# A change to a kernel

A Trainium2 kernel in raw Bass. Each change is traced through the code before it is run; then its result is given, and at the end why.

## The inputs

From the reference program:

~~~python
D_MODEL = 1024
BATCH = 1
SEQ = 512
DEPTH = 1
HGRN_EXPAND = 128
HGRN_WIDTH = D_MODEL
HGRN_HEADS = HGRN_WIDTH // HGRN_EXPAND
HGRN_HEAD_V = HGRN_WIDTH // HGRN_HEADS
HGRN_CHUNK = 16
POOL_WINDOWS = (2, 4, 8, 16)
POOL_GROUPS = len(POOL_WINDOWS)
POOL_WIDTH = D_MODEL
POOL_GROUP_DIM = POOL_WIDTH // POOL_GROUPS
D_FF = 4 * D_MODEL
IN_COLS = 4 * HGRN_WIDTH + POOL_WIDTH + 2 * D_MODEL
DEEPNORM_ALPHA = (2.0 * DEPTH) ** 0.25
DEEPNORM_BETA = (8.0 * DEPTH) ** -0.25
LN_EPS = 1e-5
RMS_EPS = 1e-6
DEPTH_2 = 2
HEAD_DIM = 64
FOX_HEADS = 8
RET_HEADS = 8
FOX_WIDTH = FOX_HEADS * HEAD_DIM
RET_WIDTH = RET_HEADS * HEAD_DIM
EVEN_MIX_WIDTH = FOX_WIDTH + RET_WIDTH
FOX_Q_BLOCK = 128
RET_CHUNK = 128
EVEN_SIZES = (FOX_WIDTH, FOX_WIDTH, FOX_WIDTH, FOX_HEADS, RET_WIDTH, RET_WIDTH, RET_WIDTH, EVEN_MIX_WIDTH)
EVEN_IN = sum(EVEN_SIZES)
EVEN_SPLITS = tuple(int(v) for v in np.cumsum(EVEN_SIZES)[:-1])
NSA_HEADS = 16
NSA_KV_GROUPS = 4
N_BRANCH = 3
CMP_BLOCK = 32
def setup_inputs(seed=0):
    out = dict(first_inputs(seed))
    for name, value in second_inputs(seed + 1).items():
        if name != "x":
            out[name + "_2"] = value
    return out
def setup_inputs(seed=0):
    import zlib
    import numpy as np
    out = dict(_drawn_inputs(seed))
    spreads = {}
    factors = {'lb_logits': 5.079,
     'hgrn_norm_g': 6.294,
     'pool_scale': 3.667,
     'even_b_f_2': 41.875,
     'even_gn_g_2': 2.906,
     'odd_norm_g_2': 3.447,
     'odd_b_gate_2': 7.003,
     'odd_pe_k_2': 8.0,
     'odd_pe_v_2': 3.591}
    for name, (base, spread) in spreads.items():
        noise = np.random.default_rng([zlib.crc32(name.encode()), seed]).standard_normal(out[name].shape)
        drawn = base * np.exp(spread * noise) if base else spread * noise
        out[name] = __import__('jax').numpy.asarray(drawn.astype(out[name].dtype))
    for name, factor in factors.items():
        out[name] = (out[name] * factor).astype(out[name].dtype)
    return out
~~~

## The kernel

This version passes the check below. Parts that the changes do not touch are left out, as marked.

~~~python
from contextlib import ExitStack
import numpy as np
import concourse.bass as bass
from concourse import mybir
F32 = mybir.dt.float32
U32 = mybir.dt.uint32
F16 = mybir.dt.float16
ALU = mybir.AluOpType
ACT = mybir.ActivationFunctionType
AX_X = mybir.AxisListType.X
RMAX = bass.bass_isa.ReduceOp.max
P = 128
SEQ = 512
DM = 1024
TT = SEQ // P
KC = DM // P
SLOTW = 256
NSLOT = 3
NHIGH = 2
# ... lines 20 to 25 left out
HD = 64
NH = 16
NG = 4
NC = 31
LN_EPS = 1e-5
RMS_EPS = 1e-6
GN_EPS = 1e-5
ALPHA = 2.0 ** 0.25
# ... lines 34 to 50 left out
    tok = (np.arange(TT)[None, :] * P + p[:, None])[:, :, None]
# ... lines 52 to 60 left out
    c["eps"] = np.tile(np.array([LN_EPS, RMS_EPS, GN_EPS, 1.0], np.float32), (P, 1))
    lg = np.log(1.0 - 2.0 ** (-5.0 - np.arange(8)))
    pos = np.arange(SEQ)
    up = np.exp(lg[:, None] * pos[None, :])
    dn = np.exp(-lg[:, None] * pos[None, :]) * HD ** -0.5
# ... lines 66 to 75 left out
def build(nc, a, out):
# ... lines 77 to 79 left out
    with ctx:
        def sb(name, shape, dt=F32):
# ... lines 82 to 84 left out
        wring = sb("wring", [P, NSLOT, KC, SLOTW])
        whigh = sb("whigh", [P, NHIGH, KC, SLOTW], F16)
        xT = sb("xT", [P, KC, SEQ])
        slab = [sb(f"slab{i}", [P, 8, SEQ]) for i in range(6)]
        side = sb("side", [P, 18, SEQ])
        res = side[:, 0:8, :].rearrange("p (t h) n -> p t (h n)", t=TT)
        scr = sb("scr", [P, 6, SEQ])
        ident = sb("ident", [P, P])
# ... lines 93 to 107 left out
        eps = sb("eps", [P, 4])
        stat = sb("stat", [P, TT, 20])
# ... lines 110 to 116 left out
        hbias = sb("hbias", [P, 4])
        ps = [ctx.enter_context(nc.psum_tensor(f"bank{i}", [P, SEQ], F32)) for i in range(8)]
# ... lines 119 to 130 stand in the diff
        stream.append(("wp", a["w_pool"][0].rearrange("g (k p) d -> p (g k) d", p=P), SLOTW, 8))
        add("f", W, 1024, 1024)
# ... lines 133 to 166 left out
        SPLIT = {"pool", "gb", "f", "q", "v", "og", "ga", "wa", "up0", "up1", "up2", "up3", "qf", "kf", "vf", "fl", "qr",
                 "kr", "vr", "ze", "kc", "vc", "ks", "kw", "vs", "vw", "gl", "qo", "zo"}
        split_slots = [i for i, (key, *_) in enumerate(stream) if key in SPLIT]
        NSPLIT = len(split_slots)
        wexp = sb("wexp", [P, NSPLIT])
        wsc = sb("wsc", [P, NSPLIT])
        winv = sb("winv", [P, NSPLIT])
        INPUTS = ("tr0", "gated", "ln1", "rms_e", "rms_o")
        xexp = sb("xexp", [P, 8])
        xsc = sb("xsc", [P, 8])
# ... lines 177 to 186 left out
        def slot_at(key, slot):
            return [i for i, (k, *_) in enumerate(stream) if k == key][slot]
        def split_index(key, slot=0):
# ... lines 190 to 202 left out
        w_in = [sem(f"w_in{j}") for j in range(NSLOT)]
        x_in = [sem(f"x_in{t}") for t in range(TT)]
        act_chain = sem("act_chain")
        dve_chain = sem("dve_chain")
        S = {}
        mm_done, act_read, dve_read = sem("mm_done"), sem("act_read"), sem("dve_read")
        mlp = [(f"{x}{b}", n) for b in range(4) for x, n in (("up", 8), ("dn", 16))]
        counted = {}
        for s, kind, stages in (
            (mm_done, "_mm", [("tr0", 8), ("pool", 8), ("gb", 8), ("wp", 8), ("f", 8), ("q", 8), ("v", 16), ("wa", 8), ("o1", 16), ("ln1", 8), *mlp, ("rms_e", 8), ("qf", 4), ("kf", 4),
                              ("vf", 8), ("fl", 1), ("qr", 4), ("kr", 4), ("vr", 8), ("ze", 8), ("oe", 16), ("rms_o", 8),
                              ("kc", 2), ("vc", 2), ("ck", 2), ("cv", 2), ("cmp", 2), ("ks", 2), ("kw", 2), ("vs", 4),
                              ("vw", 4), ("gl", 4), ("qo", 8), ("zo", 8), ("oo", 16)]),
            (act_read, "_ev", [("pool", 8), ("gb", 8), ("f", 8), ("v", 16),
                               *[x for x in mlp if x[0][0] == "u"], ("qf", 4), ("kf", 4), ("vf", 8), ("fl", 1),
                               ("vr", 8), ("kc", 2), ("vc", 2), ("cmp", 2), ("ks", 2), ("kw", 2), ("vs", 4),
                               ("vw", 4), ("qo", 8)]),
            (dve_read, "_ev", [("tr0", 8), ("wp", 8), ("q", 8), ("wa", 8), ("o1", 16), ("ln1", 8),
                               *[x for x in mlp if x[0][0] == "d"], ("rms_e", 8), ("qr", 4),
                               ("kr", 4), ("ze", 8), ("oe", 16), ("rms_o", 8), ("gl", 4), ("zo", 8), ("oo", 16)]),
        ):
            n = 0
            for stage, results in stages:
                counted[stage + kind] = (s, n)
                n += results
        def s_(name):
            if name in counted:
                return counted[name][0]
            if name not in S:
                S[name] = sem(name)
            return S[name]
        def n_(name, n):
            return n + (counted[name][1] if name in counted else 0)
        def counter():
            counts = {}
            def own(s):
                counts[s] = counts.get(s, 0) + 1
                return counts[s]
# ... lines 241 to 260 left out
        gain = {
            "ln1": (scr[:, 2:4, :], a["ln1_g"]), "ln1_b": (scr[:, 4:6, :], a["ln1_b"]),
            "ln2": (scr[:, 2:4, :], a["ln2_g"]), "ln2_b": (scr[:, 4:6, :], a["ln2_b"]),
            "rms_e": (slab[1][:, 0:2, :], a["even_norm_g_2"]), "rms_o": (slab[0][:, 0:2, :], a["odd_norm_g_2"]),
            "rms_f": (bytok(slab[4])[:, 2:4, 512:DM], a["final_g_2"].rearrange("(o n) -> o n", o=1)),
        }
        pooledT, mixT, kT, qT, vslab, gateT = slab
        xhalves = halves(xT[:, :, :])
# ... lines 269 to 271 left out
        normed = bytok(slab[5])
# ... lines 273 to 288 left out
        w2 = [side[:, 10, 128 * i:128 * i + 128].rearrange("p (k n) -> p k n", k=2) for i in (0, 1)]
# ... lines 290 to 310 left out
        FOX, NSA = Att("fox", 8, 1), Att("nsa", NH, 2)
        SCR_S = 4
        TPB = ps[3:6]
# ... lines 314 to 377 left out
        def _(pe):
            at = [0]
            def slot(key):
                i = at[0]
                assert stream[i][0] == key, (stream[i][0], key)
                at[0] += 1
                if key in SPLIT:
                    n = split_slots.index(i)
                    pe.wait_ge(s_("w_low"), n + 1)
                    return whigh[:, n % NHIGH, :, :], low_of(i)
                pe.wait_ge(w_in[i % NSLOT], 16 * (i // NSLOT + 1))
                return wring[:, i % NSLOT, :, :]
            def feat_tile(name, w, wcol, src, bank, width=P):
                (wh, wl), (xh, xl) = w, src
                for k in range(KC):
                    pe.matmul(bank, wh[:, k, wcol:wcol + width], xh[:, k, :], start=k == 0, stop=False)
# ... lines 394 to 406 stand in the diff
                    for t in range(TT):
# ... lines 408 to 437 stand in the diff
                Q = [qT[:, h, :]] + [side[:, 9 * b + 5 + i, :] for i in range(4)]
                for i in range(6):
                    r = 6 * h + i
                    if r >= 4:
                        h0, i0 = divmod(r - 4, 6)
# ... lines 443 to 446 left out
                    bank = SA[r % 4]
                    pe.wait_ge(s_("hg_lv"), 6 * h + min(i + 1, 5) + (i >= 4))
                    if i < 4:
                        kk, qq = (kT[:, h, :], Q[0]) if i == 0 else (K[i - 1], Q[i - 1])
                        for j in range(TT):
                            mm = pe.matmul(bank[:, j * P:(j + 1) * P], kk[:, j * P:(j + 1) * P],
                                           qq[:, j * P:(j + 1) * P], start=True, stop=True)
                    elif i == 4:
                        pe.matmul(bank[:, 0:P], K[3][:, 0:P], Q[3][:, P:2 * P], start=True, stop=True)
                        pe.matmul(bank[:, P:3 * P], K[4][:, 0:P], Q[4][:, 2 * P:4 * P], start=True, stop=True)
                        mm = pe.matmul(bank[:, 3 * P:4 * P], K[3][:, 2 * P:3 * P], Q[3][:, 3 * P:4 * P],
# ... lines 458 to 579 left out
            def compressed_attention():
                for g in range(NG + 1):
                    if g < NG:
                        if g >= 2:
                            pe.wait_ge(s_("cs_ev"), 4 * (g - 1))
                        for hg in range(4):
                            h = 4 * g + hg
                            r = h % 2 * HD
                            for t in range(TT):
                                c = (hg // 2 * TT + t) * NC
                                mm = pe.matmul(SA[2 * (g % 2) + hg % 2][:, c:c + NC], NSA.q(h, t), kcmp[r:r + HD, g * NC:(g + 1) * NC],
                                               start=True, stop=True)
                        mm.then_inc(s_("cs_mm"), 1)
                    if g >= 1:
                        pe.wait_ge(s_("cs_p"), g)
                        for hg in range(4):
# ... lines 596 to 598 left out
                            for t in range(TT):
                                c = (hg * TT + t) * NC
# ... lines 601 to 607 stand in the diff
            feat("gb", 8, xhalves, SB)
            pe.wait_ge(s_("pool_ev"), n_("pool_ev", 8))
            w = slot("wp")
            for m in range(8):
# ... lines 612 to 614 left out
                for k in range(2):
                    mm = pe.matmul(SA[m % 4][:, :], w[:, m // 2 * 2 + k, m % 2 * P:(m % 2 + 1) * P],
# ... lines 617 to 647 left out
            pe.wait_ge(s_("gated"), 8)
# ... lines 649 to 671 stand in the diff
            w = slot("fl")
            pe.wait_ge(s_("kf_ev"), n_("kf_ev", 4))
            feat_tile("fl", w, 0, xhalves, SA[0][0:8, :], width=8)
            pe.wait_ge(s_("vf_ev"), n_("vf_ev", 8))
            feat("qr", 4, xhalves, SB)
# ... lines 677 to 687 left out
            pe.wait_ge(s_("fox_y"), 4)
# ... lines 689 to 699 stand in the diff
            feat("ks", 2, xhalves, SA)
            feat("kw", 2, xhalves, SB)
            pe.wait_ge(s_("ks_ev"), n_("ks_ev", 2))
            tok("vs", 1, xhalves, SA)
# ... lines 704 to 716 left out
            pe.wait_ge(s_("kw_ev"), n_("kw_ev", 2))
# ... lines 718 to 724 stand in the diff
            own = counter()
            def ev(name, n, dst, func=ACT.Copy, bank=None, **kw):
# ... lines 727 to 737 stand in the diff
                                   scale=xsc[:, c:c + 1]).then_inc(s_("x_high"), 1)
            def high(i):
                if i < len(stream) and stream[i][0] in SPLIT:
                    n, m = split_slots.index(i), stream[i][2]
                    if n >= NHIGH:
                        key, _, _, results = stream[split_slots[n - NHIGH]]
                        act.wait_ge(s_(key + "_mm"), n_(key + "_mm", results))
                    act.wait_ge(s_("w_scale"), n + 1)
                    act.activation(whigh[:, n % NHIGH, :, 0:m], wring[:, i % NSLOT, :, 0:m], ACT.Copy,
                                   scale=wsc[:, n:n + 1]).then_inc(s_("w_high"), 1)
            def period(key, slot=0):
                high(slot_at(key, slot) + 1)
            def rstd(name, kind, t):
                act.wait_ge(s_(name + "_v"), n_(name + "_v", t + 1))
                v = stat[:, t, 16:17]
                e, sc = (0, 1.0) if kind == "ln" else (1, 1.0 / DM)
                act.activation(v, v, ACT.Ln, bias=eps[:, e:e + 1], scale=sc).then_inc(act_chain, 1)
# ... lines 755 to 768 stand in the diff
                if m % 2 == 0:
                    period("pool", m // 2)
                if m >= 2:
                    act.wait_ge(s_("pooled"), m - 1)
                ev("pool", m, vpad[m % 2][:, CH:], bank=SA[m % 4][:, :], scale=undo("pool", m // 2))
# ... lines 774 to 844 left out
            for h in range(HEADS_H + 2):
# ... lines 846 to 849 left out
                if h < HEADS_H:
                    ev("og", h, gateT[:, h, :], ACT.Sigmoid, bank=SB[2][:, :], scale=undo("og", h // 2))
                    high(first_og + h + 1)
                if h >= 2:
                    act.wait_ge(s_("gate_x"), h - 1)
                    act.activation(ghalves[0][:, h - 2, :], qT[:, h - 2, :], ACT.Copy, scale=xsc[:, 1:2]).then_inc(s_("gate_high"), 1)
                if 1 <= h <= HEADS_H:
# ... lines 857 to 867 stand in the diff
                        period(f"up{b}", m // 2)
# ... lines 869 to 882 stand in the diff
                ev("qf", m, slab[0][:, m, :], bank=SB[m][:, :], scale=undo_q("qf", m // 2))
            for m in range(4):
                if m % 2 == 0:
                    period("kf", m // 2)
# ... lines 887 to 894 left out
            ins = act.activation(frow[0], SA[0][0:8, :], ACT.Identity, bias=bf_[:, 0:1], scale=undo("fl", 0)[0:8, :])
# ... lines 896 to 966 left out
            for h in range(8):
                for j in range(TT):
# ... lines 969 to 971 left out
                    act.activation(pT(h)[:, j, j * P:], SA[j][:, j * P:], ACT.Copy).then_inc(s_("rt_ea"), 1)
# ... lines 973 to 975 left out
                if h % 2 == 1 and h >= 3:
# ... lines 977 to 988 stand in the diff
                    act.wait_ge(s_(name + "_mm"), n_(name + "_mm", m + 1))
                    bank = (SA, SB)[x][m]
                    for o in range(2):
                        r = slice(o * HD, o * HD + HD)
                        act.activation(a2[x][0:HD, 2 * m + o, :], bank[r, :], ACT.Copy, scale=undo(name, 0)[r, :])
                        ins = act.activation(a2[x][HD:P, 2 * m + o, 0:SEQ - 1], bank[r, 1:SEQ], ACT.Copy, scale=undo(name, 0)[r, :])
                    ins.then_inc(s_(name + "_ev"), 1)
                    act.wait_ge(s_(name + "_ev"), own(s_(name + "_ev")))
            for x in range(2):
# ... lines 998 to 1001 left out
                for m in range(2):
                    c = 2 * x + m
                    banks = (SA, SB)[x]
                    act.activation(hbias[:, c:c + 1], banks[2 + m][:, 0:1], ACT.Copy).then_inc(act_chain, 1)
                    act.wait_ge(act_chain, own(act_chain))
                    act.activation(hsig[:, 128 * c:128 * c + NG * NC], banks[m][:, 0:NG * NC], ACT.Sigmoid,
                                   bias=hbias[:, c:c + 1]).then_inc(s_("hid_sg"), 1)
# ... lines 1009 to 1047 left out
            for g in range(NG + 1):
                if g < NG:
                    act.wait_ge(s_("cs_d"), g + 1)
                    act.activation(csc[g % 2], csc[g % 2], ACT.Exp, scale=-1.0).then_inc(s_("cs_e"), 1)
                    act.wait_ge(s_("cs_e"), own(s_("cs_e")))
                if g >= 1:
                    for hg in range(4):
                        n = 4 * (g - 1) + hg
                        act.wait_ge(s_("ct_mm"), n + 1)
# ... lines 1057 to 1065 stand in the diff
            def scale_of(e, sc, inv, factor):
                dve.tensor_scalar(e, e, LEAST, None, ALU.max).then_inc(dve_chain, 1)
# ... lines 1068 to 1074 left out
                dve.reciprocal(sc, e).then_inc(dve_chain, 1)
# ... lines 1076 to 1096 left out
            def measure(i):
                if i < len(stream) and stream[i][0] in SPLIT:
                    key, _, m, _ = stream[i]
                    n = split_slots.index(i)
                    c = slice(n, n + 1)
                    dve.wait_ge(w_in[i % NSLOT], 16 * (i // NSLOT + 1))
                    dve.tensor_reduce(wsc[:, c], wring[:, i % NSLOT, :, 0:m], mybir.AxisListType.XY, ALU.max,
                                      apply_absolute_value=True).then_inc(s_("w_max"), 1)
                    dve.wait_ge(s_("w_all"), n + 1)
                    x = input_of(i)
                    last = scale_of(wexp[:, c], wsc[:, c], winv[:, c], xinv[:, x:x + 1])
                    if key in QSLOTS:
                        q = QSLOTS[key] + i - first_slot(key)
                        last = dve.tensor_scalar(invq[:, q:q + 1], winv[:, c], float(P) ** -0.5 if key == "q" else -HD ** -0.5,
                                                 None, ALU.mult)
                    last.then_inc(s_("w_scale"), 1)
                    dve.wait_ge(s_("w_scale"), own(s_("w_scale")))
            def low(i):
                if i < len(stream) and stream[i][0] in SPLIT:
                    n, m = split_slots.index(i), stream[i][2]
                    dve.wait_ge(s_("w_high"), n + 1)
                    dve.scalar_tensor_tensor(low_of(i)[:, :, 0:m], wring[:, i % NSLOT, :, 0:m], wsc[:, n:n + 1],
                                             whigh[:, n % NHIGH, :, 0:m], ALU.mult, ALU.subtract).then_inc(s_("w_low"), 1)
            def before(key, slot=0):
# ... lines 1121 to 1130 stand in the diff
                                             xhalves[0][:, 4 * h:4 * h + 4, t * P:(t + 1) * P], ALU.mult,
# ... lines 1132 to 1181 stand in the diff
                dve.wait_ge(x_in[t], 16)
                dve.tensor_reduce(xmax[:, t:t + 1], res[:, t, :], AX_X, ALU.max, apply_absolute_value=True).then_inc(dve_chain, 1)
                dve.wait_ge(dve_chain, own(dve_chain))
# ... lines 1185 to 1191 stand in the diff
            dve.wait_ge(consts_in, NCONST)
            dve.tensor_reduce(xmax[:, 1:2], ng[:, :], AX_X, ALU.max, apply_absolute_value=True).then_inc(s_("x_max"), 1)
# ... lines 1194 to 1269 left out
            def hgrn_levels(h):
                b = h % 2
                K = [side[:, 9 * b + i, :] for i in range(5)]
                Q = [qT[:, h, :]] + [side[:, 9 * b + 5 + i, :] for i in range(4)]
# ... lines 1274 to 1359 left out
            for m in range(8):
# ... lines 1361 to 1364 left out
                dve.scalar_tensor_tensor(kT[:, m, :], SB[m % 4][:, :], undo("wa", m // 2), kT[:, m, :], ALU.mult, ALU.mult).then_inc(dve_chain, 1)
                dve.wait_ge(dve_chain, own(dve_chain))
                dve.tensor_tensor(mixT[:, m, :], mixT[:, m, :], kT[:, m, :], ALU.add).then_inc(s_("wa_ev"), 1)
                dve.wait_ge(s_("wa_ev"), own(s_("wa_ev")))
                if m % 2 == 1:
# ... lines 1370 to 1377 stand in the diff
                        before(f"up{b}", m // 2)
                    dve.wait_ge(s_(f"up{b}_ev"), n_(f"up{b}_ev", m + 1))
                    if m == 0 and b >= 2:
                        dve.wait_ge(s_(f"dn{b - 2}_mm"), n_(f"dn{b - 2}_mm", 16))
# ... lines 1382 to 1384 left out
                    if m % 2 == 1:
                        after(f"up{b}", m // 2)
                if b == 3:
# ... lines 1388 to 1398 stand in the diff
                        before(name, m // 2)
                    dve.wait_ge(s_(name + "_mm"), n_(name + "_mm", m + 1))
                    dve.scalar_tensor_tensor(slab[1][:, o + m, :], banks[m][:, :], undo(name, m // 2), slab[3][:, o + m, :],
                                             ALU.mult, ALU.mult).then_inc(s_(name + "_ev"), 1)
# ... lines 1403 to 1473 left out
                dve.tensor_tensor(A.y(m), ob[:, :], slab[5][:, m, :], ALU.mult).then_inc(s_(n + "_y"), 1)
# ... lines 1475 to 1495 left out
            dve.tensor_tensor(scr[:, 1, :], scr[:, 0, :], SB[2][:, :], ALU.subtract).then_inc(s_("rt_cen"), 1)
# ... lines 1497 to 1499 left out
            dve.wait_ge(dve_chain, own(dve_chain))
            dve.tensor_tensor(slab[2][:, 4 + ret_out, :], scr[:, 4, :], slab[5][:, 4 + ret_out, :], ALU.mult)\
# ... lines 1502 to 1509 stand in the diff
                    after(key, i)
            for x in range(2):
# ... lines 1512 to 1524 left out
                dve.scalar_tensor_tensor(gates[:, t, :], SA[t][:, 0:48], undo("gl", 0), bgate[:, :], ALU.mult, ALU.add).then_inc(s_("gl_ev"), 1)
# ... lines 1526 to 1532 left out
            for g in range(NG):
# ... lines 1534 to 1553 left out
                dve.reciprocal(rc, sm).then_inc(dve_chain, 1)
# ... lines 1555 to 1559 left out
                dve.wait_ge(dve_chain, own(dve_chain))
                x4 = csc[b].rearrange("p (h n) -> p h n", h=4)
# ... lines 1562 to 1569 stand in the diff
    "even_norm_g_2": None, "even_w_in_2": None, "even_b_f_2": None, "even_gn_g_2": None, "even_w_out_2": None,
    "odd_norm_g_2": None, "odd_w_in_2": None, "odd_b_gate_2": None, "odd_pe_k_2": None, "odd_pe_v_2": None,
# ... lines 1572 to 1588 left out
~~~

## The check

Each version is built for the chip and then run in the instruction-level simulator with its race detector on. The run must end, and the outputs must be finite and agree with the reference within bounds. A version can fail by a data race, a semaphore race, a deadlock, NaN or inf, wrong values, a read of memory that it has not written, or a refusal by the build. The simulator fills memory that was never written with NaN and refuses most reads of bytes that still belong to an earlier tile.

## Change 1, to the kernel above

~~~diff
--- before.py
+++ after.py
@@ -119,12 +119,14 @@
         SA, SB = ps[0:4], ps[4:8]
         block = ctx.enter_context(nc.Block())
         stream = []
+        PAIRED = {"o1", "dn3", "oe", "oo"}
         def cols(w, c0, n=SLOTW):
             return w[:, c0:c0 + n].rearrange("(k p) n -> p k n", p=P)
         def add(key, w, c0, n, tiles=2):
             for i, c in enumerate(range(0, n, SLOTW)):
                 m = min(SLOTW, n - c)
-                stream.append((key, cols(w, c0 + c, m), m, tiles * (i + 1)))
+                last = 15 if key in PAIRED and i == 2 else tiles * (i + 1)
+                stream.append((key, cols(w, c0 + c, m), m, last))
         W = a["w_in"][0]
         add("pool", W, 4096, 1024)
         add("gb", W, 6144, 1024)
@@ -394,13 +396,25 @@
                     pe.matmul(bank, wh[:, k, wcol:wcol + width], xl[:, k, :], start=False, stop=False)
                     mm = pe.matmul(bank, wl[:, k, wcol:wcol + width], xh[:, k, :], start=False, stop=k == KC - 1)
                 mm.then_inc(s_(name + "_mm"), 1)
-            def feat(name, nm, src, banks):
-                for n in range(nm):
+            def feat(name, nm, src, banks, first=0):
+                for n in range(first, nm):
                     if n >= 4:
                         pe.wait_ge(s_(name + "_ev"), n_(name + "_ev", n - 3))
                     if n % 2 == 0:
                         w = slot(name)
                     feat_tile(name, w, n % 2 * P, src, banks[n % 4][:, :])
+            def tok_tile(name, w, t, src, bank):
+                tt = slice(t * P, (t + 1) * P)
+                for k in range(KC):
+                    if name in SPLIT:
+                        (wh, wl), (xh, xl) = w, src
+                        width = bank.shape[-1]
+                        pe.matmul(bank, xh[:, k, tt], wh[:, k, 0:width], start=k == 0, stop=False)
+                        pe.matmul(bank, xh[:, k, tt], wl[:, k, 0:width], start=False, stop=False)
+                        mm = pe.matmul(bank, xl[:, k, tt], wh[:, k, 0:width], start=False, stop=k == KC - 1)
+                    else:
+                        mm = pe.matmul(bank, src[:, k, tt], w[:, k, :], start=k == 0, stop=k == KC - 1)
+                mm.then_inc(s_(name + "_mm"), 1)
             def tok(name, nslots, src, banks, width=SLOTW):
                 for s in range(nslots):
                     w = slot(name)
@@ -408,30 +422,49 @@
                         n = s * TT + t
                         if n >= 4:
                             pe.wait_ge(s_(name + "_ev"), n_(name + "_ev", n - 3))
-                        bank, tt = banks[n % 4][:, 0:width], slice(t * P, (t + 1) * P)
+                        tok_tile(name, w, t, src, banks[n % 4][:, 0:width])
+            def turn_tile(name, src, banks, t):
+                for h in range(2):
+                    n = 2 * t + h
+                    if n >= 4:
+                        pe.wait_ge(s_(name + "_ev"), n_(name + "_ev", n - 3))
+                    for j in range(4):
+                        mm = pe.transpose(banks[n % 4][:, j * P:(j + 1) * P],
+                                          src[:, t, (4 * h + j) * P:(4 * h + j + 1) * P], ident[:, :])
+                    mm.then_inc(s_(name + "_mm"), 1)
+            def tok_and_norm(name, src, banks, norm, nsrc, nbanks, lag, key, fbanks):
+                tok(name, 2, src, banks)
+                w2, w3 = slot(name), slot(name)
+                for t in range(TT):
+                    for s, w in enumerate((w2, w3)):
+                        n = 8 + 2 * t + s
+                        pe.wait_ge(s_(name + "_ev"), n_(name + "_ev", n - 3))
+                        tok_tile(name, w, t, src, banks[n % 4][:, 0:SLOTW])
+                    if norm and t >= lag:
+                        pe.wait_ge(s_(norm + "_y"), t - lag + 1)
+                        turn_tile(norm, nsrc, nbanks, t - lag)
+                if not norm:
+                    return
+                for t in range(TT - lag, TT - 1):
+                    pe.wait_ge(s_(norm + "_y"), t + 1)
+                    turn_tile(norm, nsrc, nbanks, t)
+                pe.wait_ge(s_(name + "_ev"), n_(name + "_ev", 16))
+                pe.wait_ge(s_(norm + "_ev"), n_(norm + "_ev", 6))
+                wh, wl = slot(key)
+                xh, xl = xhalves
+                for part in (slice(0, 3 * P), slice(3 * P, SEQ)):
+                    if part.start > 0:
+                        pe.wait_ge(s_(norm + "_y"), TT)
+                        turn_tile(norm, nsrc, nbanks, TT - 1)
+                        pe.wait_ge(s_(norm + "_ev"), n_(norm + "_ev", 8))
+                    for m in range(2):
                         for k in range(KC):
-                            if name in SPLIT:
-                                (wh, wl), (xh, xl) = w, src
-                                pe.matmul(bank, xh[:, k, tt], wh[:, k, 0:width], start=k == 0, stop=False)
-                                pe.matmul(bank, xh[:, k, tt], wl[:, k, 0:width], start=False, stop=False)
-                                mm = pe.matmul(bank, xl[:, k, tt], wh[:, k, 0:width], start=False, stop=k == KC - 1)
-                            else:
-                                mm = pe.matmul(bank, src[:, k, tt], w[:, k, 0:width], start=k == 0, stop=k == KC - 1)
-                        mm.then_inc(s_(name + "_mm"), 1)
-            def turn(name, src, banks):
-                for t in range(TT):
-                    if name == "tr0":
-                        pe.wait_ge(x_in[t], 16)
-                    else:
-                        pe.wait_ge(s_(name + "_y"), n_(name + "_y", t + 1))
-                    for h in range(2):
-                        n = 2 * t + h
-                        if n >= 4:
-                            pe.wait_ge(s_(name + "_ev"), n_(name + "_ev", n - 3))
-                        for j in range(4):
-                            mm = pe.transpose(banks[n % 4][:, j * P:(j + 1) * P],
-                                              src[:, t, (4 * h + j) * P:(4 * h + j + 1) * P], ident[:, :])
-                        mm.then_inc(s_(name + "_mm"), 1)
+                            bank, ww = fbanks[m][:, part], slice(m * P, (m + 1) * P)
+                            pe.matmul(bank, wh[:, k, ww], xh[:, k, part], start=k == 0, stop=False)
+                            pe.matmul(bank, wh[:, k, ww], xl[:, k, part], start=False, stop=False)
+                            mm = pe.matmul(bank, wl[:, k, ww], xh[:, k, part], start=False, stop=k == KC - 1)
+                        if part.start > 0:
+                            mm.then_inc(s_(key + "_mm"), 1)
             def hgrn_scores(h):
                 b = h % 2
                 K = [side[:, 9 * b + i, :] for i in range(5)]
@@ -601,7 +634,9 @@
                                 mm = pe.transpose(SB[n % 4][0:NC, t * P:(t + 1) * P], csc[(g - 1) % 2][:, c:c + NC], ident[:, :])
                             mm.then_inc(s_("ct_mm"), 1)
             pe.wait_ge(ident_in, 16)
-            turn("tr0", res, SB)
+            for t in range(TT):
+                pe.wait_ge(x_in[t], 16)
+                turn_tile("tr0", res, SB, t)
             pe.wait_ge(s_("tr0_ev"), n_("tr0_ev", 8))
             feat("pool", 8, xhalves, SA)
             pe.wait_ge(consts_in, NCONST)
@@ -649,23 +684,17 @@
             feat("wa", 8, ghalves, SB)
             pe.wait_ge(s_("ga_ev"), n_("ga_ev", 8))
             pe.wait_ge(s_("wa_ev"), n_("wa_ev", 8))
-            tok("o1", 4, mixT, SA)
-            turn("ln1", res, SB)
+            tok_and_norm("o1", mixT, SA, "ln1", res, SB, 1, "up0", SA)
             for b in range(4):
-                if b == 0:
-                    pe.wait_ge(s_("ln1_ev"), n_("ln1_ev", 8))
-                    pe.wait_ge(s_("o1_ev"), n_("o1_ev", 16))
-                else:
+                if b > 0:
                     pe.wait_ge(s_(f"up{b - 1}_ev"), n_(f"up{b - 1}_ev", 8))
                     pe.wait_ge(s_(f"dn{b - 1}_ev"), n_(f"dn{b - 1}_ev", 16))
-                feat(f"up{b}", 8, xhalves, SA)
+                feat(f"up{b}", 8, xhalves, SA, first=0 if b else 2)
                 pe.wait_ge(s_(f"hid{b}"), 8)
-                tok(f"dn{b}", 4, slab[2 * (b % 2)], SB)
-            pe.wait_ge(s_("up3_ev"), 8)
-            turn("rms_e", normed, SA)
-            pe.wait_ge(s_("rms_e_ev"), n_("rms_e_ev", 8))
-            pe.wait_ge(s_("dn3_ev"), 16)
-            feat("qf", 4, xhalves, SB)
+                if b < 3:
+                    tok(f"dn{b}", 4, slab[2 * (b % 2)], SB)
+            tok_and_norm("dn3", slab[2], SB, "rms_e", normed, SA, 2, "qf", SB)
+            feat("qf", 4, xhalves, SB, first=2)
             feat("kf", 4, xhalves, SA)
             pe.wait_ge(s_("qf_ev"), n_("qf_ev", 4))
             tok("vf", 2, xhalves, SB)
@@ -689,11 +718,7 @@
             pe.wait_ge(s_("fox_te"), len(FOX.steps))
             retention()
             pe.wait_ge(s_("yr"), 4)
-            tok("oe", 4, slab[2], SA)
-            turn("rms_o", normed, SB)
-            pe.wait_ge(s_("rms_o_ev"), n_("rms_o_ev", 8))
-            pe.wait_ge(s_("oe_ev"), n_("oe_ev", 16))
-            feat("kc", 2, xhalves, SA)
+            tok_and_norm("oe", slab[2], SA, "rms_o", normed, SB, 1, "kc", SA)
             feat("vc", 2, xhalves, SB)
             compress()
             pe.wait_ge(s_("cmp_ev"), n_("cmp_ev", 2))
@@ -718,7 +743,7 @@
             attention(NSA)
             pe.wait_ge(s_("nsa_y"), 8)
             pe.wait_ge(s_("nsa_te"), len(NSA.steps))
-            tok("oo", 4, slab[1], SA)
+            tok_and_norm("oo", slab[1], SA, None, None, None, 0, None, None)
             assert at[0] == len(stream)
         @block.scalar
         def _(act):
@@ -727,11 +752,56 @@
                 act.wait_ge(s_(name + "_mm"), n_(name + "_mm", n + 1))
                 act.activation(dst, bank, func, **kw).then_inc(s_(name + "_ev"), 1)
                 act.wait_ge(s_(name + "_ev"), own(s_(name + "_ev")))
-            def turned(name, banks):
+            def turned(name, banks, t):
                 c = INPUTS.index(name)
                 act.wait_ge(s_("x_scale"), c + 1)
-                for n in range(8):
-                    t, h = divmod(n, 2)
+                for h in range(2):
+                    n = 2 * t + h
+                    act.wait_ge(s_(name + "_mm"), n_(name + "_mm", n + 1))
+                    act.activation(xhalves[0][:, 4 * h:4 * h + 4, t * P:(t + 1) * P],
+                                   banks[n % 4][:, :].rearrange("p (j n) -> p j n", j=4), ACT.Copy,
+                                   scale=xsc[:, c:c + 1]).then_inc(s_("x_high"), 1)
+            def high(i):
+                if i < len(stream) and stream[i][0] in SPLIT:
+                    n, m = split_slots.index(i), stream[i][2]
+                    if n >= NHIGH:
+                        key, _, _, results = stream[split_slots[n - NHIGH]]
+                        act.wait_ge(s_(key + "_mm"), n_(key + "_mm", results))
+                    act.wait_ge(s_("w_scale"), n + 1)
+                    act.activation(whigh[:, n % NHIGH, :, 0:m], wring[:, i % NSLOT, :, 0:m], ACT.Copy,
+                                   scale=wsc[:, n:n + 1]).then_inc(s_("w_high"), 1)
+            def period(key, slot=0):
+                high(slot_at(key, slot) + 1)
+            def root(name, kind, t):
+                act.wait_ge(s_(name + "_v"), t + 1)
+                c = 16 if kind == "ln" else 17
+                e, sc = (0, 1.0) if kind == "ln" else (1, 1.0 / DM)
+                act.activation(stat[:, t, c:c + 1], stat[:, t, c:c + 1], ACT.Sqrt, bias=eps[:, e:e + 1],
+                               scale=sc).then_inc(s_(name + "_r"), 1)
+            def squares(name, t, x):
+                act.wait_ge(s_(x), t + 1)
+                act.activation(scr[:, 0:2, :].rearrange("p a n -> p (a n)"), res[:, t, :], ACT.Square,
+                               accum_out=stat[:, t, 17:18]).then_inc(s_(name + "_v"), 1)
+            def norms(ln, rms, banks, key, x=None):
+                lag = 2 if ln and rms else 1
+                for t in range(TT):
+                    if ln:
+                        root(ln, "ln", t)
+                    if rms:
+                        squares(rms, t, x or ln + "_y")
+                        root(rms, "rms", t)
+                    if banks and t >= lag:
+                        turned(rms or ln, banks, t - lag)
+                    if key and t == 2:
+                        high(slot_at(key, 0))
+                if banks:
+                    for t in range(TT - lag, TT):
+                        turned(rms or ln, banks, t)
+            def turned(name, banks, t):
+                c = INPUTS.index(name)
+                act.wait_ge(s_("x_scale"), c + 1)
+                for h in range(2):
+                    n = 2 * t + h
                     act.wait_ge(s_(name + "_mm"), n_(name + "_mm", n + 1))
                     act.activation(xhalves[0][:, 4 * h:4 * h + 4, t * P:(t + 1) * P],
                                    banks[n % 4][:, :].rearrange("p (j n) -> p j n", j=4), ACT.Copy,
@@ -755,14 +825,10 @@
                 act.wait_ge(act_chain, own(act_chain))
                 act.activation(v, v, ACT.Exp, scale=-0.5).then_inc(s_(name + "_r"), 1)
                 act.wait_ge(s_(name + "_r"), own(s_(name + "_r")))
-            def squares(name, t):
-                act.wait_ge(s_(name + "_x"), n_(name + "_x", t + 1))
-                act.activation(scr[:, 0:2, :].rearrange("p a n -> p (a n)"), res[:, t, :], ACT.Square,
-                               accum_out=stat[:, t, 16:17]).then_inc(s_(name + "_v"), 1)
-                act.wait_ge(s_(name + "_v"), own(s_(name + "_v")))
             for dst, src in const_loads:
                 act.dma_start(dst, src, allow_slow_non_contiguous=True).then_inc(consts_in, 16)
-            turned("tr0", SB)
+            for t in range(TT):
+                turned("tr0", SB, t)
             high(0)
             act.wait_ge(s_("pads"), 1)
             for m in range(8):
@@ -857,11 +923,7 @@
                     hgrn_square(h - 1)
             for i in range(4):
                 period("wa", i)
-            for i in range(4):
-                period("o1", i)
-            for t in range(TT):
-                rstd("ln1", "ln", t)
-            turned("ln1", SB)
+            norms("ln1", None, SB, "up0")
             for b in range(4):
                 for m in range(8):
                     if m % 2 == 0:
@@ -869,14 +931,10 @@
                     if m >= 2 or b > 0:
                         act.wait_ge(s_(f"hid{b}" if m >= 2 else f"hid{b - 1}"), n_(f"hid{b}" if m >= 2 else f"hid{b - 1}", m - 1 if m >= 2 else 7 + m))
                     ev(f"up{b}", m, scr[:, m % 2, :], ACT.Relu, bank=SA[m % 4][:, :], scale=undo(f"up{b}", m // 2))
-                for i in range(4):
-                    period(f"dn{b}", i)
-            for t in range(TT):
-                rstd("ln2", "ln", t)
-            for t in range(TT):
-                squares("rms_e", t)
-                rstd("rms_e", "rms", t)
-            turned("rms_e", SA)
+                if b < 3:
+                    for i in range(4):
+                        period(f"dn{b}", i)
+            norms("ln2", "rms_e", SA, "qf")
             for m in range(4):
                 if m % 2 == 0:
                     period("qf", m // 2)
@@ -977,12 +1035,7 @@
                     pair_stats((h - 3) // 2)
             pair(3)
             pair_stats(3)
-            for i in range(4):
-                period("oe", i)
-            for t in range(TT):
-                squares("rms_o", t)
-                rstd("rms_o", "rms", t)
-            turned("rms_o", SB)
+            norms(None, "rms_o", SB, "kc", x="oe_x")
             for x, name in enumerate(("kc", "vc")):
                 period(name)
                 for m in range(2):
@@ -1057,9 +1110,7 @@
                         act.activation(pcmp(n), SB[n % 4][0:NC, :], ACT.Copy).then_inc(s_("ct_ev"), 1)
                         act.wait_ge(s_("ct_ev"), own(s_("ct_ev")))
             attention(NSA)
-            for t in range(TT):
-                squares("rms_f", t)
-                rstd("rms_f", "rms", t)
+            norms(None, "rms_f", None, None, x="oo_x")
         @block.vector
         def _(dve):
             own = counter()
@@ -1121,10 +1172,10 @@
                 low(slot_at(key, slot) + 1)
             def after(key, slot=0):
                 measure(slot_at(key, slot) + 2)
-            def turned_low(name, banks, ns):
+            def turned_low(name, banks, t):
                 i = INPUTS.index(name)
-                for n in ns:
-                    t, h = divmod(n, 2)
+                for h in range(2):
+                    n = 2 * t + h
                     dve.wait_ge(s_("x_high"), 8 * (i - (i > 0)) + n + 1)
                     dve.scalar_tensor_tensor(xhalves[1][:, 4 * h:4 * h + 4, t * P:(t + 1) * P],
                                              banks[n % 4][:, :].rearrange("p (j n) -> p j n", j=4), xsc[:, i:i + 1],
@@ -1132,50 +1183,68 @@
                                              ALU.subtract).then_inc(s_(name + "_ev"), 1)
             def folded(x):
                 return x.rearrange("p (a n) -> p a n", a=2)
-            def norm(name, kind, dst, banks=None):
-                dve.wait_ge(s_(name + "_gain"), 16)
-                g = gain[name][0]
-                if kind == "ln":
-                    dve.wait_ge(s_(name + "_b_gain"), 16)
+            def layer_norm(name, t):
+                x = folded(res[:, t, :])
+                for i in range(2):
+                    ins = dve.bn_stats(stat[:, t, 6 * i:6 * i + 6], res[:, t, i * 512:(i + 1) * 512])
+                ins.then_inc(dve_chain, 1)
+                dve.wait_ge(dve_chain, own(dve_chain))
+                dve.bn_aggr(stat[:, t, 15:17], stat[:, t, 0:12]).then_inc(s_(name + "_v"), 1)
+                dve.wait_ge(s_(name + "_v"), t + 1)
+                dve.scalar_tensor_tensor(x, x, stat[:, t, 15:16], gain[name][0], ALU.subtract, ALU.mult).then_inc(dve_chain, 1)
+                scaled = own(dve_chain)
+                dve.wait_ge(s_(name + "_r"), t + 1)
+                dve.reciprocal(stat[:, t, 16:17], stat[:, t, 16:17]).then_inc(dve_chain, 1)
+                dve.wait_ge(dve_chain, own(dve_chain))
+                dve.scalar_tensor_tensor(x, x, stat[:, t, 16:17], gain[name + "_b"][0], ALU.mult, ALU.add).then_inc(s_(name + "_y"), 1)
+            def rms_norm(name, dst, t):
+                dve.wait_ge(s_(name + "_r"), t + 1)
+                dve.reciprocal(stat[:, t, 17:18], stat[:, t, 17:18]).then_inc(dve_chain, 1)
+                dve.wait_ge(dve_chain, own(dve_chain))
+                dve.scalar_tensor_tensor(folded(dst[:, t, :]), folded(res[:, t, :]), stat[:, t, 17:18], gain[name][0],
+                                         ALU.mult, ALU.mult).then_inc(s_(name + "_y"), 1)
+            def add(name, n, s, t, banks, alpha):
+                dve.wait_ge(s_(name + "_mm"), n_(name + "_mm", n + 1))
+                r = res[:, t, s * SLOTW:(s + 1) * SLOTW]
+                dve.scalar_tensor_tensor(r, r, alpha, banks[n % 4][:, 0:SLOTW], ALU.mult, ALU.add).then_inc(s_(name + "_ev"), 1)
+            def add_into(name, banks, alpha):
+                for s in range(4):
+                    before(name, s)
                     for t in range(TT):
-                        st = stat[:, t, 0:12].rearrange("p (a b) -> p a b", a=2)
-                        for i in range(2):
-                            ins = dve.bn_stats(st[:, i, :], res[:, t, i * 512:(i + 1) * 512])
-                        ins.then_inc(dve_chain, 1)
-                        dve.wait_ge(dve_chain, own(dve_chain))
-                        dve.bn_aggr(stat[:, t, 15:17], stat[:, t, 0:12]).then_inc(s_(name + "_v"), 1)
-                        dve.wait_ge(s_(name + "_v"), own(s_(name + "_v")))
+                        add(name, 4 * s + t, s, t, banks, alpha)
+                    after(name, s)
+            def add_and_norm(name, banks, alpha, ln, rms, dst, nbanks, key):
+                for s in range(2):
+                    for t in range(TT):
+                        add(name, 4 * s + t, s, t, banks, alpha)
+                for g in ([ln, ln + "_b"] if ln else []) + ([rms] if rms else []):
+                    dve.wait_ge(s_(g + "_gain"), 16)
                 for t in range(TT):
-                    dve.wait_ge(s_(name + "_r"), n_(name + "_r", t + 1))
-                    if kind == "ln":
-                        dve.tensor_scalar(res[:, t, :], res[:, t, :], stat[:, t, 15:16], stat[:, t, 16:17],
-                                          ALU.subtract, ALU.mult).then_inc(dve_chain, 1)
-                        dve.wait_ge(dve_chain, own(dve_chain))
-                        dve.tensor_tensor(folded(res[:, t, :]), folded(res[:, t, :]), g, ALU.mult).then_inc(dve_chain, 1)
-                        dve.wait_ge(dve_chain, own(dve_chain))
-                        ins = dve.tensor_tensor(folded(res[:, t, :]), folded(res[:, t, :]), gain[name + "_b"][0], ALU.add)
+                    for s in (2, 3):
+                        add(name, 8 + 2 * t + s - 2, s, t, banks, alpha)
+                    dve.wait_ge(s_(name + "_ev"), n_(name + "_ev", 10 + 2 * t))
+                    if ln:
+                        layer_norm(ln, t)
                     else:
-                        ins = dve.scalar_tensor_tensor(folded(dst[:, t, :]), folded(res[:, t, :]), stat[:, t, 16:17], g,
-                                                       ALU.mult, ALU.mult)
-                    ins.then_inc(s_(name + "_y"), 1)
-                    if banks and t >= 1:
-                        turned_low(name, banks, range(2 * t - 2, 2 * t))
-                if banks:
-                    turned_low(name, banks, range(6, 8))
-            def add_into(name, banks, alpha, done=None):
-                for n in range(16):
-                    s, t = divmod(n, TT)
-                    if t == 0:
-                        before(name, s)
-                    dve.wait_ge(s_(name + "_mm"), n_(name + "_mm", n + 1))
-                    r = res[:, t, s * SLOTW:(s + 1) * SLOTW]
-                    ins = dve.scalar_tensor_tensor(r, r, alpha, banks[n % 4][:, 0:SLOTW], ALU.mult, ALU.add)
-                    ins.then_inc(s_(name + "_ev"), 1)
-                    if t == TT - 1:
-                        after(name, s)
-                dve.wait_ge(s_(name + "_ev"), n_(name + "_ev", 16))
-                if done:
-                    dve.sem_inc(s_(done), TT)
+                        dve.sem_inc(s_(name + "_x"), 1)
+                    if rms and t >= 1:
+                        rms_norm(rms, dst, t - 1)
+                    if key and t == 1:
+                        measure(slot_at(key, 0))
+                    if key and t == 3:
+                        low(slot_at(key, 0))
+                    lag = 2 if ln and rms else 1
+                    if nbanks and t >= lag + 1:
+                        turned_low(rms or ln, nbanks, t - lag - 1)
+                if rms and ln:
+                    turned_low(rms, nbanks, 1)
+                if rms:
+                    rms_norm(rms, dst, TT - 1)
+                if nbanks:
+                    turned_low(rms or ln, nbanks, 2)
+                    turned_low(rms or ln, nbanks, 3)
+                if key:
+                    measure(slot_at(key, 0) + 1)
             dve.memset(pads[:, 0:4 * PADW], 0.0).then_inc(s_("pads"), 1)
             dve.wait_ge(s_("pads"), own(s_("pads")))
             for t in range(TT):
@@ -1185,7 +1254,8 @@
             dve.tensor_reduce(xmax[:, 0:1], xmax[:, 0:4], AX_X, ALU.max).then_inc(s_("x_max"), 1)
             dve.wait_ge(s_("x_all"), 1)
             input_scale("tr0")
-            turned_low("tr0", SB, range(8))
+            for t in range(TT):
+                turned_low("tr0", SB, t)
             measure(0)
             low(0)
             measure(1)
@@ -1370,8 +1440,7 @@
                     after("wa", m // 2)
             norm_bound("ln1")
             dve.wait_ge(s_("x_again"), 16 * TT)
-            add_into("o1", SA, ALPHA)
-            norm("ln1", "ln", res, SB)
+            add_and_norm("o1", SA, ALPHA, "ln1", None, None, SB, "up0")
             for b in range(4):
                 for m in range(8):
                     if m % 2 == 0:
@@ -1388,11 +1457,9 @@
                     norm_bound("rms_e")
                 if b == 0:
                     dve.wait_ge(s_("ln1_mm"), n_("ln1_mm", 8))
-                add_into(f"dn{b}", SB, ALPHA if b == 0 else 1.0)
-            norm("ln2", "ln", res)
-            dve.wait_ge(s_("ln2_y"), TT)
-            dve.sem_inc(s_("rms_e_x"), TT)
-            norm("rms_e", "rms", normed, SA)
+                if b < 3:
+                    add_into(f"dn{b}", SB, ALPHA if b == 0 else 1.0)
+            add_and_norm("dn3", SB, 1.0, "ln2", "rms_e", normed, SA, "qf")
             def decayed(name, banks, o):
                 for m in range(4):
                     if m % 2 == 0:
@@ -1502,8 +1569,7 @@
                 .then_inc(s_("yr"), 1)
             dve.wait_ge(s_("yr"), own(s_("yr")))
             norm_bound("rms_o")
-            add_into("oe", SA, 1.0, done="rms_o_x")
-            norm("rms_o", "rms", normed, SB)
+            add_and_norm("oe", SA, 1.0, None, "rms_o", normed, SB, "kc")
             for key, slots in (("kc", 1), ("vc", 1), ("ck", 2)):
                 for i in range(slots):
                     before(key, i)
@@ -1562,8 +1628,7 @@
                 dve.tensor_tensor(x4, x4, cmask.unsqueeze(1).to_broadcast([P, 4, TT * NC]), ALU.mult).then_inc(s_("cs_p"), 1)
                 dve.wait_ge(s_("cs_p"), own(s_("cs_p")))
             attention(NSA)
-            add_into("oo", SA, 1.0, done="rms_f_x")
-            norm("rms_f", "rms", res)
+            add_and_norm("oo", SA, 1.0, None, "rms_f", res, None, None)
 _INS = {
     "x": None, "w_in": None, "lb_logits": None, "hgrn_norm_g": None, "w_a": None, "w_pool": None, "pool_scale": None,
     "w_out": None, "ln1_g": None, "ln1_b": None, "w_up": None, "w_down": None, "ln2_g": None, "ln2_b": None,
~~~

### Trace

1. The hunks, in order.
 - `PAIRED`: the third slot of o1, dn3, oe and oo gets last result 15.
 - PE: `feat` gains `first`; `tok_tile`, `turn_tile` and `tok_and_norm` are new. They touch SA/SB, `xhalves`, `res`/`normed`, and the `_mm`, `_ev`, `_y` semaphores.
 - PE calls: tr0, o1/ln1/up0, dn3/rms_e/qf, oe/rms_o/kc and oo use them.
 - ACT: `turned` works per t (defined twice, as is `high`); `root`, `squares` and `norms` use `stat` columns 16 and 17 and Sqrt.
 - DVE: `layer_norm`, `rms_norm`, `add`, `add_into` and `add_and_norm` replace `norm` and the old `add_into`; `turned_low` works per t.
 - The `counted` table, printed before the engines, is in no hunk.

2. Does the ring release a paired slot at the right count? In `tok_and_norm` slot 2 makes results n = 8, 10, 12, 14, and slot 3 makes 9, 11, 13, 15. The last use of slot 2 is n = 14, count 15. If the count held o1 results alone, `last = 15` would be right. The loader's own lines are left out.

3. Do PE and DVE agree on result order and bank? PE uses `n = 8 + 2 * t + s` and `banks[n % 4]`. DVE uses `8 + 2 * t + s - 2` with s in (2, 3): t=0 gives 8, 9 (banks 0, 1); t=2 gives 12, 13 (banks 0, 1); t=3 gives 14, 15 (banks 2, 3). Columns `s * SLOTW` match w2 and w3. The numbering agrees.

4. Is the split up0 product sound? Part one writes columns 0:384 of SA[0] and SA[1]; part two starts a new group at 384:512. The Trainium skill's PSUM page says `first_mm` clears bits over the bank but not data, so the finished 384 columns remain, and nothing adds to them later. `mm.then_inc` fires only in the second part, twice, and `feat(..., first=2)` continues with n = 2. Arithmetic closes here.

5. Is the layer-norm chain ordered? The first `scalar_tensor_tensor` increments `dve_chain`, and `scaled = own(dve_chain)` advances the count without a wait. The reciprocal adds one more, and `dve.wait_ge(dve_chain, own(dve_chain))` asks for the sum of both. The second product therefore sees both x and the reciprocal. Sqrt reads column 16 after `_v` ≥ t+1, and DVE's reciprocal follows `_r` ≥ t+1. The rms sum uses column 17, inside the width of 20. Those edges hold.

6. Weight splitting: up0 slot 0 is measured at t=1, made high on ACT at t=2 and low at t=3. ACT's `high` waits for `w_scale`, which DVE reaches in its t=1 trip without needing ACT's t=2 trip. DVE's `low` then waits for that `high`. No cycle is visible there.

7. Which semaphores stand behind the names now that o1 and ln1 overlap? `s_("o1_mm")` and `s_("ln1_mm")` both return `mm_done`, because both are in `counted`. The list reads `("o1", 16), ("ln1", 8)`, so with B the count before o1, `n_("o1_mm", n + 1)` is B+n+1 and `n_("ln1_mm", n + 1)` is B+16+n+1. The table assumes that all 16 o1 increments precede any ln1 increment. `dve_read` has the same layout for `o1_ev` and `ln1_ev`.

8. PE by hand for o1, lag 1. `tok` makes n=0..7: B+8. Trip t=0 makes n=8, 9: B+10. Trip t=1 makes n=10, 11: B+12; then `pe.wait_ge(s_("ln1_y"), 1)` and `turn_tile("ln1", res, SB, 0)`. Its two results carry `mm.then_inc(s_(name + "_mm"), 1)`, taking `mm_done` to B+13 and B+14. Trip t=2 then makes n=12, 13, ending at B+16; the next turn gives B+18; n=14, 15 give B+20; the later turns give B+24.

9. DVE by hand. At t=2, `add("o1", 12, 2, 2, ...)` waits for `n_("o1_mm", 13)` = B+13. That value is reached by the first ln1 transpose, issued before any matmul of n=12. DVE then reads `SA[0][:, 0:256]` while PE may be writing the same bank. Could another wait order them? DVE's x_high and `_r` waits up to that add lead back only to ACT roots and earlier data. The t=1 trip has no `turned_low`, since it requires t ≥ 2. `measure` of up0 slot 0 needs a load that slot 1's end at B+8 permits. None needs result 12.

10. Does PE's side order the pair? PE waits for `n_("o1_ev", 9)` before n=12, which protects the old read of result 8. It does not wait for DVE's read of result 12, which is meant to come after the write. Neither direction has an edge. Result 13 is the same: its wait is B+14, met by the second transpose. The skill's PSUM page calls a TensorE write beside a VectorE read of one bank and quadrant a collision.

11. Is this instead a hang? ACT's first `turned` waits for B+17, and PE reaches B+18 after the second turn, which needs only `ln1_y` ≥ 2 and no `ev` for n=2, 3. DVE's `turned_low` of t=0 at its t=2 trip then proceeds. PE's turn of n=4 waits for `dve_read` 16+1 above base; DVE has 14 after its t=2 adds, 16 after that `turned_low`, and 18 after adds 14 and 15. Progress continues, so the shared counts do not stop this first overlap.

12. Is it a semaphore race? `mm_done` is raised by PE alone. The PSUM page says that MATMULs complete in program order, so the sequence of values is fixed; the wait is met by one definite but wrong increment. The missing order is on the bank data. The release count B+15 for slot 2 is likewise met early, by n=12, so a refill of that ring slot can overlap n=14's weight reads.

13. Later places: dn3 with rms_e and oe with rms_o interleave neighbouring counted stages in the same way. For lag 2 the turn after t=2 gives B+15 and B+16 before n=14, the same fault. oo has no norm turn and is free of it.

14. Weighing: the split group, norm arithmetic and bank order hold. The first fault met is the o1 add of n=12, released by an ln1 transpose with no edge to the matmul that fills SA[0]. The missing edge exists on every schedule, even if timing happens to keep values right, so the race detector is expected to report it before any comparison. Forecast: a data race in PSUM, with wrong values as the alternative outcome.

Verdict before the run: it fails with a data race (chance of passing: 4 in 100).

### Result

The version failed with a data race.

~~~text
RaceCondition: Single-core race (core 0)
READ(wring) without proper synchronization with prior op WRITE(wring) that updates w_in2 to 208, but this READ only waited on w_in2 >= 192. The prior op is SDMA packets on HWDGE queue of SP (qSPDynamicHW) engines 0,1,2,3,4,5,6,7,8,9,10,11,12,13,14,15 (#43 on engine 0).
Prior Instruction I-131 :  SP DMACopy wait:S[mm_done]>=87 out=[dt.float32@wring_set+4096:[[6144, 128], [256, 8], [1, 256]]] in=[dt.float32@in_w_up_set+256:[[4096, 128], [524288, 8], [1, 256]]] queue=qSPDynamicHW mode=Copy oob_is_err=True cce_op=AluOpType.bypass single_packet=False ant_dge_precooked=True  update:S[w_in2]+=16
Current Instruction I-2848 :  PE Matmult wait:S[dve_read]>=43 out=[dt.float32@bank2_set:[[512, 128], [1, 256]]] in=[dt.float32@wring_set+4096:[[6144, 128], [1, 256]], dt.float32@slab1_set+384:[[4096, 128], [1, 128]]] start_tensor_calc=True stop_tensor_calc=False tile_size=(128, 128) tile_position=(0, 0) 
~~~

## Trying a fix

Step 12 found it. I-131 refills ring slot 2 for `up0` at `mm_done` >= 87, which is 72 + 15, while I-2848, result n = 14 (`dve_read` >= 43 = 32 + 11), still reads `o1`'s weights. Norm transposes need counters apart from the product stages they interleave, in all three places.

~~~diff
--- before.py
+++ after.py
@@ -209,9 +209,12 @@
         S = {}
         mm_done, act_read, dve_read = sem("mm_done"), sem("act_read"), sem("dve_read")
+        turn_mm, turn_read = sem("turn_mm"), sem("turn_read")
         mlp = [(f"{x}{b}", n) for b in range(4) for x, n in (("up", 8), ("dn", 16))]
         counted = {}
         for s, kind, stages in (
-            (mm_done, "_mm", [("tr0", 8), ("pool", 8), ("gb", 8), ("wp", 8), ("f", 8), ("q", 8), ("v", 16), ("wa", 8), ("o1", 16), ("ln1", 8), *mlp, ("rms_e", 8), ("qf", 4), ("kf", 4),
-                              ("vf", 8), ("fl", 1), ("qr", 4), ("kr", 4), ("vr", 8), ("ze", 8), ("oe", 16), ("rms_o", 8),
+            (turn_mm, "_mm", [("ln1", 8), ("rms_e", 8), ("rms_o", 8)]),
+            (turn_read, "_ev", [("ln1", 8), ("rms_e", 8), ("rms_o", 8)]),
+            (mm_done, "_mm", [("tr0", 8), ("pool", 8), ("gb", 8), ("wp", 8), ("f", 8), ("q", 8), ("v", 16), ("wa", 8), ("o1", 16), *mlp, ("qf", 4), ("kf", 4),
+                              ("vf", 8), ("fl", 1), ("qr", 4), ("kr", 4), ("vr", 8), ("ze", 8), ("oe", 16),
                               ("kc", 2), ("vc", 2), ("ck", 2), ("cv", 2), ("cmp", 2), ("ks", 2), ("kw", 2), ("vs", 4),
                               ("vw", 4), ("gl", 4), ("qo", 8), ("zo", 8), ("oo", 16)]),
@@ -220,7 +223,7 @@
                                ("vr", 8), ("kc", 2), ("vc", 2), ("cmp", 2), ("ks", 2), ("kw", 2), ("vs", 4),
                                ("vw", 4), ("qo", 8)]),
-            (dve_read, "_ev", [("tr0", 8), ("wp", 8), ("q", 8), ("wa", 8), ("o1", 16), ("ln1", 8),
-                               *[x for x in mlp if x[0][0] == "d"], ("rms_e", 8), ("qr", 4),
-                               ("kr", 4), ("ze", 8), ("oe", 16), ("rms_o", 8), ("gl", 4), ("zo", 8), ("oo", 16)]),
+            (dve_read, "_ev", [("tr0", 8), ("wp", 8), ("q", 8), ("wa", 8), ("o1", 16),
+                               *[x for x in mlp if x[0][0] == "d"], ("qr", 4),
+                               ("kr", 4), ("ze", 8), ("oe", 16), ("gl", 4), ("zo", 8), ("oo", 16)]),
         ):
             n = 0
~~~

Transposes no longer advance `mm_done`, so 87 comes only with result n = 14 of `o1`, and the adds wait for their own results; `turn_read` separates the evacuations likewise. Printed waits of the three overlapped stages form no cycle. Two more semaphores are taken, whose headroom is unseen. Waits in left-out lines that relied on `norm`'s former order or the removed `_x` semaphores could still fail, so a pass is likely but not sure. Chance of passing: 70 in 100.

The patched version passed the check.

The run confirms that with the norm transposes counted apart no race is reported, the `dn3` and `oe` places included, though none was tested alone; the patched version was not run on a chip. It cures the fault, adds no order beyond what is needed and keeps every overlap, for two more semaphores. "Transposes no longer advance `mm_done`" is too wide: those of `tr0` still do. "Need counters apart" is too strict: thresholds recomputed in the new issue order on the shared counters could serve as well. The worry over left-out lines did not come true.

## Why change 1 failed

A threshold on a cumulative count names a particular result only if the increments come in the order of the `counted` table. In the passing kernel they did: `tok("o1", 4, mixT, SA)` ended before `turn("ln1", res, SB)`, and slot 2's release count was 12, that of its last result, n = 11. In the changed kernel nothing holds the refill back until n=14 has read its weights, so a chip could read new weights there.

The trace in hindsight. The verdict, a data race, was right, but step 14's "a data race in PSUM" named the wrong memory: the reported race is on `wring`. Steps 7 and 8 decided it: the shared count, with ln1's increments placed between n=11 and n=12. Step 12 reached the reported pair.

Step 14's "The first fault met is the o1 add of n=12" is false of what was reported: the message names the weight read of n=14 against the refill DMA. The bank race of steps 9 and 10 follows from the printed waits but no message shows it. The patched version lacks it, since B+13 there needs thirteen o1 results.

Step 2 noted that the loader's lines are left out; the message's wait on `mm_done` settles that doubt for this slot. Step 13's dn3 and oe cases were never reported by a failing run; the patched version counts them apart too.

To carry over. When a change interleaves the results of two stages that share one cumulative semaphore, recompute every threshold on it in the new issue order, including the ring-refill waits. An increment of the other stage that comes before its place in the old count can release a slot or a bank early.
